# A change to a kernel

A Trainium2 kernel in raw Bass. Each change is traced through the code before it is run; then its result is given, and at the end why.

## The inputs

From the reference program:

~~~python
D_MODEL = 2048
BATCH = 1
SEQ = 256
DEPTH = 2
HEAD_DIM = 64
EPS = 1e-6
NEG = -1e30
A_WIDTH = D_MODEL // 2
A_BLOCKS = 16
A_BLOCK = A_WIDTH // A_BLOCKS
CONV_WIDTH = 4
RG_C = 8.0
B_HEADS = (D_MODEL // 2) // HEAD_DIM
B_WIDTH = B_HEADS * HEAD_DIM
DILATION_PAIRS = ((128, 1), (512, 4), (2048, 16))
EVEN_IN = 2 * A_WIDTH + 3 * B_WIDTH
EVEN_MIX = A_WIDTH + B_WIDTH
C_HEADS = D_MODEL // (2 * HEAD_DIM)
C_QK = HEAD_DIM
C_V = 2 * HEAD_DIM
ODD_IN = C_HEADS * (4 * C_QK + C_V)
ODD_MIX = C_HEADS * C_V
Q_BLOCK = 128
ROPE_THETA = 500000.0
ROT_DIM = HEAD_DIM // 4
D_FF = -(-8 * D_MODEL // (3 * 256)) * 256
N_EVEN = (DEPTH + 1) // 2
N_ODD = DEPTH // 2
kernel_name = "hybrid_rglru_dilated_diffattn_encoder"
~~~

The reference program's inputs, by name, type and shape:

~~~text
x: float32 [1, 256, 2048]
norm_mix_pre: float32 [2, 2048]
norm_mix_post: float32 [2, 2048]
norm_ffn_pre: float32 [2, 2048]
norm_ffn_post: float32 [2, 2048]
ev_w_in: float32 [1, 2048, 5120]
ev_conv_w: float32 [1, 4, 1024]
ev_conv_b: float32 [1, 1024]
ev_w_r: float32 [1, 2, 16, 64, 64]
ev_b_r: float32 [1, 2, 1024]
ev_w_i: float32 [1, 2, 16, 64, 64]
ev_b_i: float32 [1, 2, 1024]
ev_lam: float32 [1, 2, 1024]
ev_w_out: float32 [1, 2048, 2048]
od_w_in: float32 [1, 2048, 6144]
od_lam_q1: float32 [1, 64]
od_lam_k1: float32 [1, 64]
od_lam_q2: float32 [1, 64]
od_lam_k2: float32 [1, 64]
od_subln: float32 [1, 128]
od_w_out: float32 [1, 2048, 2048]
ffn_w_gate: float32 [2, 2048, 5632]
ffn_w_up: float32 [2, 2048, 5632]
ffn_w_down: float32 [2, 5632, 2048]
~~~

## The kernel

This version passes the check below. Parts that the changes do not touch are left out, as marked.

~~~python
import math
from contextlib import ExitStack
import numpy as np
import concourse.bass as bass
from concourse import mybir
F32 = mybir.dt.float32
F32R = mybir.dt.float32r
BF16 = mybir.dt.bfloat16
ALU = mybir.AluOpType
ACT = mybir.ActivationFunctionType
AX = mybir.AxisListType
P = 128
T = 256
NT = T // P
D = 2048
KC = 512
# ... lines 17 to 19 left out
NEG = -1e30
HD = 64
SCALE = HD ** -0.5
ROT = HD // 4
# ... lines 24 to 28 left out
CV = 2 * HD
# ... lines 30 to 40 left out
RG_X = 6
KEYS_SLOT = ((20, 31), (6, 12))
XP = T + CONV - 1
# ... lines 44 to 48 left out
    def __init__(self, kind, b=0, layer=None, slot=None, passes=(0, 3), src=None, what=None, g=0, t=0, c=0, i=0,
                 n=0, u=0, s=0, head=0, head_free=0, v_group=0, evac=None):
        self.kind, self.b, self.layer = kind, b, layer
# ... lines 52 to 61 left out
        self.u, self.n, self.first, self.last, self.layer = u, n, first, last, layer
# ... lines 63 to 67 left out
ENTRIES = ("P1B", "P1A", "d0", "P5A", "d1", "P5B", "P6A", "P6B", "P3B",
# ... lines 69 to 95 left out
        self.layer, self.j, self.index, self.first = layer, j, index, j == 0
# ... lines 97 to 101 left out
        return max(self.u[product + "A"], self.u[product + "B"])
    def down_half(self, j, t):
        h = 2 * len(DOWNS) * self.index + 2 * DOWNS.index(f"d{j}") + t
        return h % BANKS, h // BANKS
def drains(index, k):
    return (2 * len(DOWNS) * (index + 1) + BANKS - 1 - k) // BANKS
def loads_of(body):
    return FIRST_LOADS[len(EARLY):] if body.first else LOADS
class Part:
    def __init__(self, layer=0, tasks=None, bodies=None, tail=None):
        self.layer, self.tasks, self.bodies, self.tail = layer, tasks, bodies, tail
class Tail:
    def __init__(self, e, m):
        self.e, self.m = e, m
def ahead(u, lead):
    return u + 1 + min(lead, 1 + max(u, 0) // 2)
class Plan:
    def __init__(self):
        self.u = self.n = self.e = self.m = self.heads = self.ropes = 0
        self.stats = self.squares = self.updates = self.xm = 0
        self.y_gains, self.y_counts = {"pool": 0, "dve": 0}, {}
        self.source = {}
        self.ready, self.read, self.pt, self.parts = {}, {}, {}, []
        self.stat, self.update, self.squared, self.y_gained = {}, {}, {}, {}
        self.bodies = 0
        self.place, self.after, self.heads_of, self.head_units, self.x_read, self.wholes, self.last_body = {}, {}, [], [], [], {}, []
        self.last_ups = []
    def slot(self, w, kg, n, first, last, **where):
        self.u += 1
        return Slot(self.u - 1, kg, n, first, last, w, **where)
def mixer_slots(plan, layer):
    slots, evacs, b = [], {}, 2 * layer
    def unit(w, kg, cb, region, first, last):
        slots.append(plan.slot(w, kg, plan.n, first, last, cb=cb, region=region, layer=layer))
        plan.n += last
    if layer == 0:
        order = ([("xr", g, 2 + g) for g in range(2)] + [("gate", g, g) for g in range(2)]
                 + [(w, g, 4 + 2 * i + g) for g in range(2) for i, w in enumerate("qkv")])
        groups, w_in, w_out = 2, "ev_in", "ev_out"
    else:
        columns = {"q": 0, "k": 4, "v": 8}
        order = [(w, g, columns[w] + g) for g in range(4) for w in ("qkv" if g else "qvk")]
        groups, w_in, w_out = 4, "od_in", "od_out"
    def put(slot, front=False, **what):
        task = Task(layer=layer, b=b, **what)
        slots[slot].post.insert(0, task) if front else slots[slot].post.append(task)
        return task
    for kg in range(NC):
        for i, (_, _, cb) in enumerate(order[:2]):
            slots.append(plan.slot(w_in, kg, plan.n + i, kg == 0, kg == NC - 1, cb=cb, region="h", layer=layer))
    plan.n += 2
    for i, (what, g, cb) in enumerate(order):
        if i < 2:
            s = len(slots) - 2 + i
        else:
            for kg in range(NC):
                unit(w_in, kg, cb, "h", kg == 0, kg == NC - 1)
            s = len(slots) - 1
        head_free = plan.heads + HEADS_OF_GROUP * (g - 1) if g >= 2 else 0
        evacs[what, g] = put(s, kind="evac", what=what, g=g, n=slots[s].n, u=slots[s].u, s=s, head_free=head_free)
        if what in ("q", "k"):
            evacs[what, g].rope = plan.ropes
            plan.ropes += NT
    n_in = len(slots)
    for kg in range(NC):
        for cb in range(NC):
            unit(w_out, kg, cb, "y", True, True)
    for (what, g), evac in evacs.items():
        if what != "v":
            for t in range(NT):
                if (what, g) == ("xr", 0):
                    slots[evac.s + 1].mid.append(Task("T", b, layer, src=what, g=g, t=t, evac=evac))
                else:
                    put(evac.s + 1 + (what in ("q", "k")), kind="T", src=what, g=g, t=t, evac=evac)
    starts = [evacs["v", g].s + 1 + 2 * (layer == 0 and g == 0) for g in range(groups)]
    if layer == 1:
        starts[0] = evacs["k", 0].s + 3
    for s in range(len(slots)):
        for kind, lag in (("s0", 0), ("pt", 1), ("pv", 2), ("s", 0)):
            for g, start in enumerate(starts):
                i = s - start - lag
                if 0 <= i < HEADS_OF_GROUP:
                    task = put(s, kind=kind, g=g, i=i, n=plan.heads + HEADS_OF_GROUP * g + i, v_group=evacs["v", g].n)
                    if kind == "pt" and layer == 1:
                        slots[s].early.append(Task("difference", n=task.n))
    for g, start in enumerate(starts):
        kg = g + 2 if layer == 0 else g
        last_head = plan.heads + HEADS_OF_GROUP * (g + 1) - 1
        if layer == 1:
            put(start + HEADS_OF_GROUP + 1, kind="heads", g=g)
            slots[start + HEADS_OF_GROUP + 2].early.append(Task("heads_scale", g=g))
        for t in range(NT):
            s = n_in if kg == 2 else start + HEADS_OF_GROUP + 2
            if layer == 1 and g < groups - 1:
                s += 1
            task = Task("T", b, layer, src="tok", g=kg, t=t, head=last_head)
            slots[s].post.insert(t if kg == 2 else len(slots[s].post), task)
    plan.heads += HEADS_OF_GROUP * groups
    if layer == 0:
        slot_of = [(12, 17, 21, 25)[i // 2] + 2 * (i % 2) for i in range(AT)]
        for i, s in enumerate(slot_of):
            put(RG_FIRST + i, kind="rg_conv", i=i)
            put(s, kind="rg_gates", i=i)
# ... lines 205 to 218 left out
        put(s, kind="zero_keys", i=i)
# ... lines 220 to 256 left out
def boundary_tasks(b):
    return (lambda c, t: Task("update", b, c=c, t=t), lambda c, t: Task("T", b, src="x", g=c, t=t),
# ... lines 259 to 270 left out
        return next(i for i, task in enumerate(tasks) if task.kind == kind and task.u == u)
# ... lines 272 to 279 left out
def boundary(b, before, after):
    update, turn, square = boundary_tasks(b)
    add, y_square, rms_y, y_gain = y_tasks(b)
    s0, s1, s2, s3 = before
    a0, a1, a2, a3, a4, a5 = after
    u = s0.u
    tasks = half(s0, 0, [hi(u + 3)]) + half(s0, 1) + half(s1, 0, [lo(u + 2)], [hi(u + 4), add(s0, 1)])
    tasks += half(s1, 1, [], [lo(u + 3)]) + [add(s1, 0), y_square(s1, 0), hi(u + 5), add(s0, 0)] + half(s2, 0)
    tasks += [y_gain(1, 0, "dve"), lo(u + 4), add(s2, 0)] + half(s3, 0, [y_square(s0, 0)], [y_gain(0, 0, "dve")])
    tasks += [y_square(s2, 0), add(s3, 0), y_square(s3, 0), y_gain(2, 0), rms_y(0)] + half(s2, 1, [], [add(s1, 1)])
    tasks += [y_square(s0, 1), update(0, 0), add(s2, 1), hi(u + 6), lo(u + 5)]
# ... lines 291 to 303 left out
def last_boundary(b, before):
    update, turn, square = boundary_tasks(b)
    add, y_square, rms_y, y_gain = y_tasks(b)
    s0, s1, s2, s3 = before
    u = s0.u
    tasks = half(s0, 0) + [hi(u + 3), lo(u + 2)] + half(s1, 0) + [add(s0, 0), y_square(s0, 0), y_gain(0, 0)]
    tasks += half(s2, 0) + [add(s1, 0), y_square(s1, 0), y_gain(1, 0)] + half(s0, 1)
    tasks += [add(s2, 0), y_square(s2, 0), y_gain(2, 0), lo(u + 3), add(s0, 1), y_square(s0, 1), y_gain(0, 1)]
# ... lines 312 to 316 left out
    tasks += [update(3, 1), Task("store", c=3, n=1, t=1)]
    return tasks
def with_early_loads(tasks, body):
    ready = max(i for i, task in enumerate(tasks)
                if task.kind == "y_gain" and task.what == "pool" or task.kind == "T" and task.g == 1 and task.t == 1)
    early = [Task("early_load", src=body, what=name) for name in EARLY[:2]]
    return tasks[:ready + 1] + early + tasks[ready + 1:]
def number(plan, tasks):
    for task in tasks:
        if task.kind == "T":
            task.e = plan.e
            plan.e += 1
            if task.src != "x":
                plan.read["tok" if task.src == "tok" else "stage", task.t] = task.e
            key = {"x": ("x", task.b), "tok": ("y", task.layer)}.get(task.src, (task.src, task.layer))
            plan.ready[(*key, task.g, task.t)] = task.e
            plan.source[(*key, task.g, task.t)] = task
            if task.src == "tok":
                task.m = plan.m
                plan.m += 1
            if task.src == "x":
                task.m = plan.xm
                task.update = plan.update.get((task.b, task.g, task.t))
                plan.xm += KT
        elif task.kind == "pt":
            task.e = plan.e
            plan.e += 1
            plan.pt[task.n] = task.e
        elif task.kind in ("rms_x", "rms_y"):
            task.stat, task.sq = plan.stats, plan.squares
            plan.stat[task.kind, task.b, task.t] = plan.stats
            plan.stats += 1
        elif task.kind in ("square", "y_square"):
            task.sq, task.update = plan.squares, plan.update.get((task.b, task.c, task.t))
            task.stat = plan.stat.get(("rms_x", task.b - 1, 0))
            plan.squares += 1
            if task.kind == "y_square":
                plan.squared[task.b, task.slot.cb, task.t] = plan.squares
        elif task.kind == "y_gain":
            task.sq, task.gained = plan.squared[task.b, task.c, task.t], plan.y_gains[task.what]
            plan.y_gained[task.b, task.c, task.t] = task.what, plan.y_gains[task.what]
            plan.y_gains[task.what] += 1
            plan.y_counts[task.b] = dict(plan.y_gains)
        if task.kind in ("evac", "silu"):
            task.stat = plan.stat["rms_x", task.b, 0]
        if task.kind == "update":
            if task.b:
                task.stat, task.update = plan.stat["rms_y", task.b, task.t], plan.updates
# ... lines 365 to 367 left out
        if task.kind in ("evac", "update", "pv", "s", "silu", "gate_up"):
            task.tok_free = [plan.read.get(("tok", t)) for t in range(NT)]
            task.stage_free = [plan.read.get(("stage", t)) for t in range(NT)]
        if task.kind == "s":
            task.prev_pt = plan.pt.get(task.n - 1)
# ... lines 373 to 385 left out
def make_plan():
    plan, before = Plan(), None
    for layer in range(2):
        slots = mixer_slots(plan, layer)
        plan.heads_of.append(plan.heads)
# ... lines 391 to 398 left out
        bodies = [Body(layer, j, plan.bodies + j, plan.u + len(ENTRIES) * j, 0, 0, n_gate)
                  for j in range(NF - 1)]
        for body, after in zip(bodies, bodies[1:]):
            body.next, after.prev = after, body
        plan.head_units.append([slot.u for slot in head])
        plan.last_ups.append(head[-1].u)
        plan.bodies += NF - 1
        plan.last_body.append(plan.bodies - 1)
# ... lines 407 to 410 left out
        tasks = (start + run(slots[n_start:-NC]) + with_early_loads(boundary(2 * layer + 1, slots[-NC:], head[:-2]), bodies[0]) + head_end(head[-2:], bodies[0]))
# ... lines 412 to 415 left out
        turns = [task for task in tasks if task.kind == "T" and task.src == "x" and task.b == b]
        plan.x_read.append((max(task.sq for task in tasks if task.kind == "square" and task.b == b) + 1,
                            max(task.e for task in turns) + 1))
        for task in turns:
            if task.g >= 2:
                plan.wholes[task.e] = len(plan.wholes) + 1
        plan.parts.append(Part(layer, tasks=tasks))
        for j in range(NF - 1):
            body = bodies[j]
# ... lines 425 to 427 left out
        plan.parts.append(Part(layer, bodies=bodies, tail=Tail(plan.e, plan.m)))
# ... lines 429 to 433 left out
        before = [plan.slot("down", 0, plan.n - NC + cb, True, True, cb=cb, region="y", layer=layer) for cb in range(NC)]
# ... lines 435 to 439 left out
    plan.parts.append(Part(tasks=tasks))
# ... lines 441 to 445 left out
def place_loads(plan):
# ... lines 447 to 450 left out
        plan.place[key] = Place(buf, count[buf], [wait[:2] for wait in free[buf]])
# ... lines 452 to 465 left out
    for part in plan.parts:
        for task in part.tasks or ():
# ... lines 468 to 471 left out
        for t in range(NT if part.bodies else 0):
            free[SPILLED + t] = ((("spill", t), part.layer, part.bodies[0].base - 1),)
        for body in part.bodies or ():
# ... lines 475 to 478 left out
        if part.bodies:
            for buf in (POST_GAIN, SPILLED, SPILLED + 1):
                plan.after[part.layer, buf] = [wait[:2] for wait in free[buf]]
def trunk(nc, x, norm_mix_pre, norm_mix_post, norm_ffn_pre, norm_ffn_post,
# ... lines 483 to 485 left out
    plan = make_plan()
# ... lines 487 to 490 left out
    with ExitStack() as ctx:
        def sb(name, shape, dt=F32):
            return ctx.enter_context(nc.sbuf_tensor(name, shape, dt))
        def sem(name):
            return ctx.enter_context(nc.semaphore(name))
# ... lines 496 to 500 left out
        h_hi = sb("h_hi", [P, D // P, T], F32R)
        h_lo = sb("h_lo", [P, D // P, T], F32R)
        y_hi = sb("y_hi", [P, 2 * KT, T], F32R)
        y_lo = sb("y_lo", [P, 2 * KT, T], F32R)
        tok = sb("tok", [P, NT, KC])
        stage = sb("stage", [P, NT, KC])
        with ExitStack() as attention:
            vb = [attention.enter_context(nc.sbuf_tensor(f"vb{i}", [P, NT, KC], F32)) for i in range(2)]
            kz = attention.enter_context(nc.sbuf_tensor("kz", [P, KT, 2, T], F32))
# ... lines 510 to 512 left out
        queries = sb("queries", [P, 2, KT, T])
        prob = sb("prob", [P, 2, T])
        probT = sb("probT", [P, 2, T])
        packed = probT[:, 0, 0:P]
        logc = sb("logc", [P, NT, T])
# ... lines 518 to 522 left out
        rot = sb("rot", [P, 2, KC // HD, ROT])
# ... lines 524 to 528 left out
        rgx = sb("rgx", [P, (RG_X - 2) * T])
# ... lines 530 to 534 left out
        left_hi = {"S1A": y_hi[:, KT:2 * KT, 0:P], "S2A": y_hi[:, KT:2 * KT, P:T], "S3B": h_hi[:, 0:KT, P:T], "S4B": h_hi[:, 2 * KT:3 * KT, P:T]}
        left_lo = {"S1A": y_lo[:, KT:2 * KT, 0:P], "S2A": y_lo[:, KT:2 * KT, P:T], "S3B": h_lo[:, 0:KT, P:T], "S4B": h_lo[:, 2 * KT:3 * KT, P:T]}
# ... lines 537 to 539 left out
        spare = [prob[:, :, :].rearrange("p a b -> p (a b)"), probT[:, :, :].rearrange("p a b -> p (a b)"), rgx[:, 0:KC], rgx[:, KC:2 * KC]]
# ... lines 541 to 543 left out
        xrT = gx[:, 0:AT * XP].rearrange("p (i t) -> p i t", i=AT)
        rg_w = [gq[:, 512 * i:512 * (i + 1)].rearrange("p (g f) -> p g f", g=4) for i in range(2)]
        rg_x = [gq[:, 1024 + T * i:1024 + T * (i + 1)] for i in range(2)]
        rg_x += [rgx[:, T * i:T * (i + 1)] for i in range(RG_X - 2)]
        rg_h = gq[:, 1536:2048].rearrange("p (d t) -> p d t", d=2)
        flat = yacc[:, :, :].rearrange("p t d -> p (t d)")
        halves = [flat[:, 2048 + 512 * i:2560 + 512 * i] for i in range(4)]
        for flat_buf in (qT[1][:, :, :].rearrange("p k t -> p (k t)"), kz_flat[:, KT * T:2 * KT * T]):
            halves += [flat_buf[:, 0:512], flat_buf[:, 512:1024]]
        halves = [part.rearrange("p (d t) -> p d t", d=2) for part in halves]
        rg_r, rg_i, rg_a, rg_t = [[halves[i], halves[4 + i]] for i in range(4)]
        xT = flat.rearrange("p (k t) -> p k t", k=D // P)
        geluT = flat[:, 0:AT * T].rearrange("p (i t) -> p i t", i=AT)
        ss_y, ss_x = small[:, 0:8].rearrange("p (t c) -> p t c", t=2), small[:, 8:16].rearrange("p (t c) -> p t c", t=2)
        var_y, var_x, rstd_y, rstd_x = small[:, 16:18], small[:, 18:20], small[:, 20:22], small[:, 22:24]
        mx, nmx = small[:, 24:26], small[:, 26:28]
        den = [small[:, 28 + 2 * i:30 + 2 * i] for i in range(2)]
        rden = small[:, 32:34]
        nlam, lam_e, lam_s = small[:, 34:35], small[:, 36:38], small[:, 38:40]
        sub_ss, sub_var, sub_r = small[:, 40:48], small[:, 48:56], small[:, 56:64]
        minus_half = small[:, 64:72]
# ... lines 565 to 572 stand in the diff
        xT_in = [None] + [sem(f"xT_in{c}") for c in range(1, NC)]
        x0_hi = sem("x0_hi")
        xT_hi = sem("xT_hi")
        xT_lo = sem("xT_lo")
        first_hi = sem("first_hi")
        first_lo = sem("first_lo")
        hi_done = sem("hi_done")
        lo_done = sem("lo_done")
        half_done = sem("half_done")
        unit_done = sem("unit_done")
        acc_free = [[sem(f"acc_free{i}{t}") for t in range(NT)] for i in range(2)]
        tp_done = sem("tp_done")
        tp_free = [sem(f"tp_free{i}") for i in range(2)]
        t_hi = sem("t_hi")
        x_in = [sem(f"x_in{c}") for c in range(NC)]
        ident_in = sem("ident_in")
        par_in = sem("par_in")
        gain_in = sem("gain_in")
        pre_in = sem("pre_in")
        x_hi = sem("x_hi")
        rgw_in = [sem(f"rgw_in{i}") for i in range(2)]
# ... lines 594 to 603 left out
        s_done = sem("s_done")
        max_part = sem("max_part")
        nmx_done = sem("nmx_done")
        s_free = sem("s_free")
        exp_done = sem("exp_done")
        att_part = sem("att_part")
        att_done = sem("att_done")
        pv_done = sem("pv_done")
# ... lines 612 to 617 left out
        o_done = sem("o_done")
# ... lines 619 to 649 left out
        corner, upper = [bank[:, :, :].rearrange("p a b -> p (a b)") for bank in (sc, pv)]
# ... lines 651 to 657 left out
        block = ctx.enter_context(nc.Block())
# ... lines 659 to 678 left out
        def region_of(task):
            t = task.t
            if task.src == "x" or task.g >= 2:
                kt = KT * (task.g if task.src == "x" else task.g - 2)
                return [b[:, kt:kt + KT, t * P:(t + 1) * P] for b in (h_hi, h_lo)]
            return [b[:, KT * task.g:KT * (task.g + 1), t * P:(t + 1) * P] for b in (y_hi, y_lo)]
        def input_tile(e, k):
            bank = tp[e % 2] if k < KT // 2 else (sc, pv)[e % 2][:, :, :].rearrange("p a (b c) -> p (a b) c", b=2)
            return bank[:, k, :]
        @block.sync
        def _(sp):
# ... lines 690 to 718 left out
            def input_chunk(c):
                cols = slice(c * KC, (c + 1) * KC)
                sp.dma_start(xs[:, :, cols], x_rows[:, :, cols]).then_inc(x_in[c], 16)
            def input_T(c):
                tiles = slice(c * KT, (c + 1) * KT)
                sp.dma_start(xT[:, tiles, :], x_T.rearrange("(k p) t -> p k t", p=P)[:, tiles, :]).then_inc(xT_in[c], 16)
            def load_parameters():
# ... lines 726 to 731 left out
                for i, src in enumerate((od_lam_q1, od_lam_k1, od_lam_q2, od_lam_k2)):
                    sp.dma_start(lqk[:, HD * i:HD * (i + 1)], src[0].partition_broadcast(P)).then_inc(par_in, 16)
# ... lines 734 to 736 left out
            def recurrence_weights(i):
                for j, w in enumerate((ev_w_r, ev_w_i)):
                    for half in range(2):
                        p0 = HD * half
                        sp.dma_start(rg_w[i % 2][p0:p0 + HD, 2 * j:2 * j + 2, p0:p0 + HD],
# ... lines 742 to 752 left out
            def block_load(body, name):
                cols, rows = slice((body.j + 1) * KC, (body.j + 2) * KC), slice(body.j * KC, (body.j + 1) * KC)
                k = int(name[1])
                if name[0] == "d":
                    src = weights["down"][body.layer][rows, k * KC:(k + 1) * KC]
# ... lines 758 to 760 left out
            def load_slot(slot):
                block = NF - 1 if slot.w == "down" else slot.kg
                rows = slice(block * KC, (block + 1) * KC)
                src = weights[slot.w][slot.layer][rows, slot.cb * KC:(slot.cb + 1) * KC]
# ... lines 765 to 772 left out
            def task_of(task):
# ... lines 774 to 800 left out
                elif task.kind == "store":
                    cols = slice(task.c * KC, (task.c + task.n) * KC)
                    sp.wait_ge(upd_done, plan.update[4, task.c + task.n - 1, task.t] + 1)
                    sp.dma_start(out_rows[:, task.t, cols], xs[:, task.t, cols]).then_inc(stored, 16)
            for part in plan.parts:
# ... lines 806 to 809 left out
                for body in part.bodies:
# ... lines 811 to 814 left out
        def _(act):
            def tile_hi(kt):
                act.activation(h_hi[:, kt, :], xT[:, kt, :], ACT.Copy, scale=pre[:, 0, kt:kt + 1]).then_inc(xT_hi, 1)
# ... lines 818 to 827 left out
            def chunk_hi(c):
                act.wait_ge(xT_in[c], 16)
                for kt in range(c * KT, (c + 1) * KT):
                    tile_hi(kt)
# ... lines 832 to 860 left out
            def evac(task):
                slot, n = task.n % 2, task.n
                for t in range(NT):
# ... lines 864 to 866 left out
                    if task.what == "v":
                        if task.head_free:
                            act.wait_ge(o_done, task.head_free)
# ... lines 870 to 875 left out
                    act.activation(dst, acc[slot][t][:, :], func, scale=rstd_x[:, t:t + 1]).then_inc(acc_free[slot][t], 1)
            def input_hi(task):
                act.wait_ge(tp_done, task.e + 1)
                dst = region_of(task)[0]
                for k in range(KT):
                    kt = KT * task.g + k
                    act.activation(dst[:, k, :], input_tile(task.e, k), ACT.Copy,
                                   scale=pre[:, task.b, kt:kt + 1]).then_inc(x_hi, 1)
                    if k % 2 and task.e in plan.wholes:
                        for j in (k - 1, k):
                            kt = KT * task.g + j
                            ins = act.activation(yacc[:, task.t, kt * P:(kt + 1) * P], input_tile(task.e, j), ACT.Copy,
                                                 scale=pre[:, task.b, kt:kt + 1])
                        ins.then_inc(whole_done, 1)
            def transposed(task):
# ... lines 891 to 902 left out
                else:
                    if task.evac.head_free:
                        act.wait_ge(o_done, task.evac.head_free)
# ... lines 906 to 908 left out
                        keys_transposed(task)
                        return
                    dst = qT[task.g % 2][:, :, t0:t0 + P]
                act.activation(dst, tp[task.e % 2][:, :, :], ACT.Copy).then_inc(tp_free[task.e % 2], 1)
            def keys_transposed(task):
                t0, src = task.t * P, tp[task.e % 2]
                act.wait_ge(keys_zero, 2 * task.layer + min(task.g, 1) + 1)
                for m in range(2):
                    rows = slice(HD * m, HD * (m + 1))
                    ins = act.activation(keys[task.g % 2][rows, :, m, t0:t0 + P], src[rows, :, :], ACT.Copy)
                ins.then_inc(tp_free[task.e % 2], 1)
            def softmax(task):
                n = task.n
                act.wait_ge(nmx_done, n + 1)
                if n >= 2:
                    act.wait_ge(o_done, n - 1)
                if task.layer == 0:
                    for t in range(NT):
                        ins = act.activation(prob[:, t, :], prob[:, t, :], ACT.Exp, scale=SCALE, bias=nmx[:, t:t + 1],
                                             accum_out=den[n % 2][:, t:t + 1])
                    ins.then_inc(exp_done, 1)
# ... lines 930 to 936 stand in the diff
                n = task.n
                act.wait_ge(tp_done, task.e + 1)
                if n:
                    act.wait_ge(pv_done, n)
                flat_tp = tp[task.e % 2][:, :, :].rearrange("p a b -> p (a b)")
                flat_pt = probT[:, :, :].rearrange("p a b -> p (a b)")
                cols = 2 * T if task.layer == 0 else T
                act.activation(flat_pt[:, 0:cols], flat_tp[:, 0:cols], ACT.Copy).then_inc(tp_free[task.e % 2], 1)
            def values(task):
                if task.layer == 1:
                    hd, t = task.i // 2, task.i % 2
                    act.wait_ge(o_done, task.n + 1)
                    if task.n > 16:
                        act.wait_ge(sub_sq, task.n - 16)
                    if task.i == 0 and task.g:
                        act.wait_ge(sub_var_done, task.g)
                    act.activation(probT[:, 1, 0:CV], tok[:, t, hd * CV:(hd + 1) * CV], ACT.Square,
                                   accum_out=sub_ss[:, task.i:task.i + 1]).then_inc(sub_sq, 1)
            def parameters(i):
                if i == 0:
                    act.wait_ge(par_T, 1)
                    act.activation(par[:, :], sc[:, :, :].rearrange("p a b -> p (a b)")[:, 0:PAR], ACT.Copy).then_inc(par_sb, 1)
                elif i == 1:
                    act.wait_ge(prep_v, 1)
                    act.activation(poly[:, 0, :], poly[:, 1, :], ACT.Exp, scale=-1.0).then_inc(prep_a, 1)
                    act.wait_ge(prep_v, 4)
                    act.activation(lam_e, lam_s, ACT.Exp).then_inc(prep_a, 1)
            def gates(i):
# ... lines 965 to 970 left out
                for d in range(2):
                    col = AT * d + i
                    act.activation(r[:, d, :], sc[:, d, :], ACT.Tanh, scale=0.5, bias=par[:, C_BR + col:C_BR + col + 1]).then_inc(rg_act, 1)
                    act.activation(gate_i[:, d, :], pv[:, d, :], ACT.Tanh, scale=0.5, bias=par[:, C_BI + col:C_BI + col + 1]).then_inc(rg_act, 1)
                act.wait_ge(rg_act, RG_ACT * i + 4)
                for d in range(2):
                    col = AT * d + i
                    act.activation(a[:, d, :], r[:, d, :], ACT.Exp, scale=hc[:, 1, col:col + 1], bias=hc[:, 1, col:col + 1]).then_inc(rg_act, 1)
                    act.activation(tanh[:, d, :], r[:, d, :], ACT.Tanh, scale=hc[:, 0, col:col + 1], bias=hc[:, 0, col:col + 1]).then_inc(rg_act, 1)
# ... lines 980 to 986 left out
            def task_of(task):
                if task.kind == "T":
# ... lines 989 to 1008 left out
                elif task.kind == "pt":
                    prob_transposed(task)
                elif task.kind == "pv":
# ... lines 1012 to 1018 left out
            def silu(n, u, free):
                for t in range(NT):
                    wait_product(act, u, t)
                    free(t)
                    act.activation(stage[:, t, :], acc[n % 2][t][:, :], ACT.Silu, scale=rstd_x[:, t:t + 1]).then_inc(acc_free[n % 2][t], 1)
# ... lines 1024 to 1026 left out
            def left_high(name, layer):
# ... lines 1028 to 1030 left out
                act.activation(left_hi[name], spare_of[name].rearrange("p (k c) -> p k c", k=KT), ACT.Copy,
                               scale=-1.0 if name[:2] == "S2" else 1.0).then_inc(left_hi_done, 1)
# ... lines 1033 to 1051 left out
            def silu_part(body, t):
# ... lines 1053 to 1057 left out
                act.activation(stage[:, t, :], corner if t else gate_low, ACT.Silu, scale=rstd_x[:, t:t + 1]).then_inc(silu_done[t], 1)
# ... lines 1059 to 1166 left out
            for part in plan.parts:
# ... lines 1168 to 1171 left out
                first_block(part.bodies[0])
                for body in part.bodies[1:]:
                    block(body)
                unload(part.bodies[-1], 2, 0)
                unload(part.bodies[-1], 2, 1)
# ... lines 1177 to 1179 left out
        def _(pe):
            def warm_up():
                pe.wait_ge(zero_done, 2)
                for _ in range(WARM_UP):
                    pe.matmul(acc[1][1][:, 0:T], gq[:, 0:P], gq[:, 0:T], start=True, stop=True)
            def tile_unit(slot):
                u, n = slot.u, slot.n
                for k in range(KT):
                    for j, (a, w) in enumerate(((1, w_hi[u]), (1, w_lo[u]), (0, w_hi[u]))):
# ... lines 1189 to 1192 left out
                        kt = KT * slot.kg + k
                        if u % 2 == 0 and j == 0:
                            pe.wait_ge(*((xT_hi, kt) if kt else (x0_hi, 1)))
                        if u % 2 == 0 and j == 2:
                            pe.wait_ge(xT_lo, kt + 1)
                        for t in range(NT):
                            mm = pe.matmul(acc[n][t][:, :], operand(slot.lhs, a, k, t), w[:, k, :],
                                           start=slot.first and k == 0 and j == 0, stop=False)
                            if k == KT - 1 and j == 2:
                                mm.then_inc(unit_done if t else half_done, 1)
            def product(u, n, lhs, first, last, t, passes=(0, 3), high=None, low=None):
                hi_tile, lo_tile = w_hi[u % HI], w_lo[u % LO]
                for j in range(*passes):
# ... lines 1206 to 1216 left out
                    for k in range(KT):
                        mm = pe.matmul(acc[n % 2][t][:, :], operand(lhs, a, k, t), w[:, k, :],
                                       start=first and k == 0 and j == 0, stop=last and k == KT - 1 and j == 2)
                if passes[1] == 3:
                    mm.then_inc(unit_done if t else half_done, 1)
            def single(u, bank, a_hi, a_lo, start, stop, continues):
                hi_tile, lo_tile = w_hi[u % HI], w_lo[u % LO]
                pe.wait_ge(hi_done, u + 1)
                for j, (a, w) in enumerate(((a_hi, hi_tile), (a_hi, lo_tile), (a_lo, hi_tile))):
                    if j == 1:
                        pe.wait_ge(lo_done, u + 1)
                    for k in range(KT):
                        mm = pe.matmul(bank, a[:, k, :], w[:, k, :], start=start and k == 0 and j == 0, stop=stop and k == KT - 1 and j == 2,
                                       skip_group_check=continues)
                        if k == 0 and j == 0:
                            mm.then_inc(half_done, 1)
                mm.then_inc(unit_done, 1)
            def rows(kg, t):
                return [b[:, kg * KT:(kg + 1) * KT, t * P:(t + 1) * P] for b in (h_hi, h_lo)]
            def transposes(e, pieces):
                if e >= 2:
                    pe.wait_ge(tp_free[e % 2], e // 2)
                for dst, src in pieces:
                    ins = pe.transpose(dst, src, ident[:, :])
                ins.then_inc(tp_done, 1)
            def quarter(e, src, t):
                return [(tp[e % 2][:, k, :], src[:, t, k * P:(k + 1) * P]) for k in range(KT)]
            def task_of(task):
# ... lines 1245 to 1263 left out
                elif task.kind == "T":
# ... lines 1265 to 1269 left out
                    elif task.src == "tok":
                        if task.layer == 0:
                            pe.wait_ge(o_done, task.head + 1)
# ... lines 1273 to 1287 left out
                elif task.kind == "par" and task.i == 0:
                    pe.wait_ge(ident_in, 16)
                    pe.wait_ge(par_in, 16 * 12)
                    pe.transpose(sc[:, :, :].rearrange("p a b -> p (a b)")[:, 0:PAR], packed[0:PAR, :], ident[0:PAR, 0:PAR]).then_inc(par_T, 1)
                elif task.kind == "rg_gates":
                    i = task.i
                    pe.wait_ge(conv_done, i + 1)
                    pe.wait_ge(rgw_in[i % 2], 64 * (i // 2 + 1))
                    if i == 0:
                        pe.wait_ge(par_sb, 1)
                    else:
                        pe.wait_ge(rg_act, RG_ACT * (i - 1) + 4)
                    for j, bank in enumerate((sc, pv)):
                        for d in range(2):
                            mm = pe.matmul(bank[:, d, :], rg_w[i % 2][:, 2 * j + d, :], rg_x[i % RG_X], start=True, stop=True)
                    mm.then_inc(gates_done, 1)
                elif task.kind == "s0":
                    n = task.n
                    if n > 16:
                        pe.wait_ge(exp_done, n)
                    elif n:
                        pe.wait_ge(s_free, n)
                    else:
                        pe.wait_ge(rg_act, RG_ACT * (AT - 1) + 4)
                    if task.i == 0:
                        for src in "qk":
                            for t in range(NT):
                                wait_event(pe, plan.ready[src, task.layer, task.g, t])
                    q, k, kt = qT[task.g % 2], keys[task.g % 2], task.i // 2
                    if task.layer == 0:
                        for t in range(NT):
                            mm = pe.matmul(sc[:, t, :], q[:, kt, t * P:(t + 1) * P], k[:, kt, task.i % 2, :],
# ... lines 1320 to 1327 stand in the diff
                        pe.wait_ge(exp_done, task.n + 1)
                        flat_tp = tp[task.e % 2][:, :, :].rearrange("p a b -> p (a b)")
                        transposes(task.e, [(flat_tp[:, j * T + t * P:j * T + (t + 1) * P], prob[:, t, j * P:(j + 1) * P])
                                            for j in range(2) for t in range(NT)])
                    else:
                        pe.wait_ge(att_done, task.n - 16 + 1)
                        transposes(task.e, [(tp[task.e % 2][:, j, :], prob[:, 0, j * P:(j + 1) * P]) for j in range(2)])
                elif task.kind == "pv":
                    n = task.n
                    wait_event(pe, plan.pt[n])
                    if n:
                        pe.wait_ge(o_done, n)
                    if task.i == 0:
                        for t in range(NT):
                            wait_acc(pe, task.v_group, t)
                    v = vb[task.g % 2]
                    if task.layer == 0:
                        for t in range(NT):
                            for j in range(2):
                                mm = pe.matmul(pv[:, 0, t * HD:(t + 1) * HD], probT[:, j, t * P:(t + 1) * P],
                                               v[:, j, task.i * HD:(task.i + 1) * HD], start=j == 0, stop=j == 1)
                    else:
                        flat_pt, hd = probT[:, 0, :], task.i // 2
                        for j in range(2):
                            mm = pe.matmul(pv[:, 0, 0:CV], flat_pt[:, j * P:(j + 1) * P], v[:, j, hd * CV:(hd + 1) * CV],
                                           start=j == 0, stop=j == 1)
                    mm.then_inc(pv_done, 1)
            warm_up()
            for part in plan.parts:
                if part.tasks:
                    for task in part.tasks:
                        task_of(task)
                    continue
                def down_operand(e, t, ready):
                    pe.wait_ge(*ready)
                    transposes(e + t, quarter(e + t, tok, t))
                def quarter_product(body, name):
# ... lines 1365 to 1367 left out
                    if name[:2] == "P1":
# ... lines 1369 to 1372 left out
                        bank, a, start = corner, rows(first, 0), opens
                    elif name[:2] == "P2":
                        if opens:
                            pe.wait_ge(copied["P1"], body.index + 1)
                        bank, a, start = gate_low, rows(second, 0), False
# ... lines 1378 to 1385 left out
                    elif name[:2] == "P4":
                        if opens:
                            pe.wait_ge(copied["P7"], body.index + 1)
                        bank, a, start = corner, rows(second, 1), False
# ... lines 1390 to 1402 left out
                def down(body, j):
                    u = body.u[f"d{j}"]
                    hi_tile, lo_tile = w_hi[u % HI], w_lo[u % LO]
                    for t in range(NT):
# ... lines 1407 to 1415 left out
                        for i, (a, w) in enumerate(((y_hi, hi_tile), (y_hi, lo_tile), (y_lo, hi_tile))):
# ... lines 1417 to 1420 left out
                            for kt in range(KT):
                                mm = pe.matmul(down_banks[k], a[:, kt, t * P:(t + 1) * P], w[:, kt, :],
                                               start=body.first and i == 0 and kt == 0, stop=i == 2 and kt == KT - 1,
                                               skip_group_check=not body.first)
                        mm.then_inc(unit_done if t else half_done, 1)
# ... lines 1426 to 1472 left out
                first_block(part.bodies[0])
                for body in part.bodies[1:]:
                    block(body)
                for t in range(NT):
                    down_operand(part.tail.e, t, (tok_ready[t], part.bodies[-1].index + 1))
        @block.vector
        def _(dve):
            def tile_lo(kt):
                dve.wait_ge(*((xT_hi, kt) if kt else (x0_hi, 1)))
                dve.scalar_tensor_tensor(h_lo[:, kt, :], xT[:, kt, :], pre[:, 0, kt:kt + 1], h_hi[:, kt, :].bitcast(F32),
# ... lines 1483 to 1494 left out
            def chunk_lo(c):
                for kt in range(c * KT, (c + 1) * KT):
                    tile_lo(kt)
# ... lines 1498 to 1516 left out
            def left_total(name, layer):
# ... lines 1518 to 1543 left out
                if name[:2] == "S1":
                    ins = dve.tensor_tensor(s1, s1, s3, ALU.subtract)
                elif name[:2] == "S3":
                    ins = dve.tensor_tensor(s3, s2, s3, ALU.subtract)
                elif name[:2] == "S2":
                    ins = dve.tensor_tensor(s2, s1, s2, ALU.add)
                else:
                    ins = dve.tensor_tensor(s4, s2, s4, ALU.subtract)
                ins.then_inc(left_sum, 1)
# ... lines 1553 to 1559 left out
            def input_lo(task):
                hi_ap, lo_ap = region_of(task)
                for k in range(KT):
                    kt = KT * task.g + k
# ... lines 1564 to 1566 left out
                    ins = dve.scalar_tensor_tensor(lo_ap[:, k, :], input_tile(task.e, k), pre[:, task.b, kt:kt + 1],
                                                   hi_ap[:, k, :].bitcast(F32), ALU.mult, ALU.subtract)
                ins.then_inc(tp_free[task.e % 2], 1)
            def mean(task):
# ... lines 1571 to 1577 left out
                dve.tensor_reduce(var, sums, AX.X, ALU.add).then_inc(var_part, 1)
                dve.wait_ge(var_part, task.stat + 1)
                dve.tensor_scalar(var, var, 1.0 / D, EPS, ALU.mult, ALU.add).then_inc(var_done, 1)
            def update(task):
# ... lines 1582 to 1587 left out
                cols = slice(task.c * KC, (task.c + 1) * KC)
# ... lines 1589 to 1591 left out
            def y_gain(task):
                dve.wait_ge(sq_done, task.sq)
                dve.wait_ge(gain_in, 16 * task.b)
                cols = slice(task.c * KC, (task.c + 1) * KC)
                y = yacc[:, task.t, cols]
                dve.tensor_tensor(y, y, post_gain[:, cols], ALU.mult).then_inc(yg_dve, 1)
            def add_output(n, u, cb, start, t):
                wait_product(dve, u, t)
                y, a = yacc[:, t, cb * KC:(cb + 1) * KC], acc[n % 2][t][:, :]
                if start:
                    dve.tensor_copy(y, a).then_inc(acc_free[n % 2][t], 1)
                else:
                    dve.tensor_tensor(y, a, y, ALU.add).then_inc(acc_free[n % 2][t], 1)
            def softmax(task):
                n = task.n
                dve.wait_ge(s_done, n + 1)
                if n:
                    dve.wait_ge(exp_done, n)
                if task.layer == 0:
                    if n:
                        dve.wait_ge(tp_done, task.prev_pt + 1)
                    for t in range(NT):
                        ins = dve.tensor_tensor_reduce(prob[:, t, :], sc[:, t, :], logc[:, t, :], 1.0, 3.0 * NEG,
                                                       ALU.add, ALU.max, mx[:, t:t + 1])
# ... lines 1616 to 1622 stand in the diff
                n, k = task.n, 3 * (task.n - 16)
                dve.wait_ge(exp_done, n + 1)
                if k:
                    dve.wait_ge(att_done, n - 16)
                dve.reciprocal(rden, den[n % 2]).then_inc(att_part, 1)
                dve.wait_ge(att_part, k + 1)
                dve.tensor_tensor(rden[:, 1:2], rden[:, 1:2], nlam, ALU.mult).then_inc(att_part, 1)
                dve.tensor_scalar(prob[:, 0, :], prob[:, 0, :], rden[:, 0:1], None, ALU.mult).then_inc(att_part, 1)
                dve.wait_ge(att_part, k + 3)
                dve.scalar_tensor_tensor(prob[:, 0, :], prob[:, 1, :], rden[:, 1:2], prob[:, 0, :], ALU.mult, ALU.add).then_inc(att_done, 1)
            def values(task):
                n = task.n
                dve.wait_ge(pv_done, n + 1)
                for t in range(NT):
                    if task.i == 0 and task.tok_free[t] is not None:
                        dve.wait_ge(tp_done, task.tok_free[t] + 1)
                if task.layer == 0:
                    if n:
                        dve.wait_ge(o_done, n)
                    dve.reciprocal(rden, den[n % 2]).then_inc(rden_done, 1)
                    dve.wait_ge(rden_done, n + 1)
                    for t in range(NT):
                        ins = dve.tensor_scalar(tok[:, t, task.i * HD:(task.i + 1) * HD], pv[:, 0, t * HD:(t + 1) * HD],
                                                rden[:, t:t + 1], None, ALU.mult)
                    ins.then_inc(o_done, 1)
                else:
                    hd, t = task.i // 2, task.i % 2
                    dve.tensor_copy(tok[:, t, hd * CV:(hd + 1) * CV], pv[:, 0, 0:CV]).then_inc(o_done, 1)
# ... lines 1651 to 1655 left out
            def heads_scale(g):
                dve.wait_ge(sub_rstd, g + 1)
                for i in range(HEADS_OF_GROUP):
                    o = tok[:, i % 2, i // 2 * CV:(i // 2 + 1) * CV]
                    ins = dve.scalar_tensor_tensor(o, o, sub_r[:, i:i + 1], sub_gain[:, :], ALU.mult, ALU.mult)
                ins.then_inc(heads_done, 1)
# ... lines 1662 to 1688 left out
            def task_of(task):
                if task.kind == "T":
# ... lines 1691 to 1728 left out
                elif task.kind == "heads":
                    heads_mean(task.g)
                elif task.kind == "pv":
# ... lines 1732 to 1741 left out
            def prep(ins):
                ins.then_inc(prep_v, 1)
                v[0] += 1
                dve.wait_ge(prep_v, v[0])
            def parameters(i):
                lam = par[:, C_LAM:C_LAM + 2 * AT]
                e, s, z, q = poly[:, 0, :], poly[:, 1, :], poly[:, 2, :], poly[:, 3, :]
                if i == 0:
# ... lines 1750 to 1752 left out
                    for j in range(2):
                        prep(dve.tensor_tensor_reduce(prob[:, j, 0:HD], lqk[:, 2 * HD * j:2 * HD * j + HD],
                                                      lqk[:, 2 * HD * j + HD:2 * HD * (j + 1)], 1.0, 0.0, ALU.mult, ALU.add,
# ... lines 1756 to 1873 left out
            for section in plan.parts:
# ... lines 1875 to 1878 left out
                first_block(section.bodies[0])
                for body in section.bodies[1:]:
                    block(body)
                gated(section.bodies[-1], 0)
                gated(section.bodies[-1], 1)
# ... lines 1884 to 1886 left out
        def _(pool):
# ... lines 1888 to 1897 left out
            def y_gain(task):
                pool.wait_ge(sq_done, task.sq)
                pool.wait_ge(gain_in, 16 * task.b)
                cols = slice(task.c * KC, (task.c + 1) * KC)
                y = yacc[:, task.t, cols]
                pool.tensor_tensor(y, y, post_gain[:, cols], ALU.mult).then_inc(yg_pool, 1)
            def rotate(task):
                for t in range(NT):
# ... lines 1906 to 1912 left out
                    heads = stage[:, t, :].rearrange("p (h e) -> p h e", e=HD)
                    h2 = ROT // 2
                    table = ropes[:, t, :].rearrange("p (o e) -> p o e", o=1)
                    def per_head(a, b):
                        return table[:, :, a:b].broadcast_to([P, KC // HD, b - a])
                    pool.tensor_tensor(rot[:, 0], heads[:, :, 0:ROT], per_head(0, ROT), ALU.mult).then_inc(rope_part, 1)
                    pool.tensor_tensor(rot[:, 1, :, 0:h2], heads[:, :, h2:ROT], per_head(ROT, ROT + h2), ALU.mult).then_inc(rope_part, 1)
                    pool.tensor_tensor(rot[:, 1, :, h2:ROT], heads[:, :, 0:h2], per_head(ROT + h2, 2 * ROT), ALU.mult).then_inc(rope_part, 1)
                    pool.wait_ge(rope_part, k + 3)
                    pool.tensor_tensor(heads[:, :, 0:ROT], rot[:, 0], rot[:, 1], ALU.add).then_inc(rope_done, 1)
            def convolve(i):
# ... lines 1924 to 1934 left out
                tmp, x_i = prob[:, 1, :], rg_x[i % RG_X]
                def tap(j, dst):
# ... lines 1937 to 1939 left out
                    pool.tensor_scalar(dst, xrT[:, i, j:j + T], *args).then_inc(conv_part, 1)
# ... lines 1941 to 1955 left out
            def task_of(task):
# ... lines 1957 to 1966 left out
                elif task.kind == "heads":
# ... lines 1968 to 1972 left out
            pool.memset(xrT[:, :, CONV // 2 + T:XP], 0.0).then_inc(zero_done, 1)
# ... lines 1974 to 1987 left out
            for section in plan.parts:
                for task in section.tasks or ():
                    task_of(task)
                for body in section.bodies or ():
# ... lines 1992 to 1995 left out
def log_counts():
    pairs = ((128, 1), (512, 4), (2048, 16))
    t, k = np.meshgrid(np.arange(T), np.arange(T), indexing="ij")
    count = sum(((t - k) % d == 0) & (abs(t - k) <= w // 2) for w, d in pairs)
    return np.where(count > 0, np.log(np.maximum(count, 1)) / SCALE, NEG).astype(np.float32)
def rope_tables():
    inv = np.float32(500000.0) ** (-np.arange(0, ROT, 2, dtype=np.float32) / np.float32(ROT))
    angle = (np.arange(T, dtype=np.float32)[:, None] * inv[None, :]).astype(np.float32)
# ... lines 2004 to 2008 left out
def kernel(**inputs):
# ... lines 2010 to 2018 left out
    arrays["x_T"] = np.ascontiguousarray(arrays["x"][0].T)
# ... lines 2020 to 2025 left out
~~~

## The check

Each version is built for the chip and then run in the instruction-level simulator with its race detector on. The run must end, and the outputs must be finite and agree with the reference within bounds. A version can fail by a data race, a semaphore race, a deadlock, NaN or inf, wrong values, a read of memory that it has not written, or a refusal by the build. The simulator fills memory that was never written with NaN and refuses most reads of bytes that still belong to an earlier tile.

## Change 1, to the kernel above

~~~diff
--- before.py
+++ after.py
@@ -565,8 +565,9 @@
         nrstd = [small[:, 72 + 2 * i:74 + 2 * i] for i in range(2)]
         acc = [[ctx.enter_context(nc.psum_tensor(f"acc{i}{t}", [P, KC], F32)) for t in range(NT)] for i in range(2)]
         tp = [ctx.enter_context(nc.psum_tensor(f"tp{i}", [P, KT, P], F32)) for i in range(2)]
-        sc = ctx.enter_context(nc.psum_tensor("sc", [P, 2, T], F32))
-        pv = ctx.enter_context(nc.psum_tensor("pv", [P, 2, T], F32))
+        heads = ctx.enter_context(nc.psum_tensor("heads", [P, 4, T], F32))
+        sc, pv = heads[:, 0:2, :], heads[:, 2:4, :]
+        scores = heads[:, 0::3, :]
         landed = [sem(f"landed{i}") for i in range(BLOCK_RAW)]
         first_landed = [[sem(f"first_landed{u}{k}") for k in range(KT - 1)] for u in range(TILE_UNITS)]
         x0_in = [sem(f"x0_in{k}") for k in range(KT)]
@@ -930,7 +931,7 @@
                 else:
                     act.wait_ge(tp_done, task.prev_pt + 1)
                     for m in range(2):
-                        ins = act.activation(prob[:, m, :], sc[:, m, :], ACT.Exp, scale=SCALE, bias=nmx[:, m:m + 1],
+                        ins = act.activation(prob[:, m, :], scores[:, m, :], ACT.Exp, scale=SCALE, bias=nmx[:, m:m + 1],
                                              accum_out=den[n % 2][:, m:m + 1])
                     ins.then_inc(exp_done, 1)
             def prob_transposed(task):
@@ -1320,8 +1321,10 @@
                                            start=True, stop=True)
                     else:
                         t = task.i % 2
-                        mm = pe.matmul(sc[:, :, :].rearrange("p m t -> p (m t)"), q[:, kt, t * P:(t + 1) * P],
-                                       k[:, kt, :, :].rearrange("p m t -> p (m t)"), start=True, stop=True)
+                        for m in range(2):
+                            rows = slice(m * HD, (m + 1) * HD)
+                            mm = pe.matmul(scores[:, m, :], q[rows, kt, t * P:(t + 1) * P], k[rows, kt, m, :],
+                                           start=True, stop=True)
                     mm.then_inc(s_done, 1)
                 elif task.kind == "pt":
                     if task.layer == 0:
@@ -1616,7 +1619,7 @@
                     ins.then_inc(s_free, 1)
                     dve.wait_ge(s_free, n + 1)
                 else:
-                    dve.tensor_reduce(mx, sc[:, :, :], AX.X, ALU.max).then_inc(max_part, 1)
+                    dve.tensor_reduce(mx, scores, AX.X, ALU.max).then_inc(max_part, 1)
                     dve.wait_ge(max_part, n - 16 + 1)
                 dve.tensor_scalar(nmx, mx, -SCALE, None, ALU.mult).then_inc(nmx_done, 1)
             def difference(task):
~~~

### Trace

1. The diff, hunk by hunk.
 - Allocation: `sc` and `pv`, two tensors of `[P, 2, T]`, become views of one `heads` of `[P, 4, T]`. `scores = heads[:, 0::3, :]` picks indices 0 and 3.
 - ACT layer-1 exponential: `sc[:, m, :]` becomes `scores[:, m, :]`.
 - PE layer-1 `s0`: one 128-row matmul of 512 columns becomes two 64-row matmuls of 256 columns, into `scores[:, 0, :]` and `scores[:, 1, :]`.
 - DVE layer-1 maximum: `sc[:, :, :]` becomes `scores`.

2. Space and placement. `heads` has 4*256*4 = 4096 bytes per partition, two banks. Four `acc` banks, two `tp` banks and these two make eight. Index 0 is bytes 0-1023 of the sc bank, index 2 bytes 0-1023 of the pv bank, and index 3 bytes 1024-2047 of the pv bank. Each matmul output has 1024 bytes and stays in one bank. Later uses (`input_tile`, `corner`, `upper`, gates) slice the views to the same shapes. The local `heads` in `rotate` does not touch the new name.

3. Do the 64-row products give the same values? `keys_transposed` writes `keys[...][rows, :, m, ...]` with `rows = slice(HD * m, HD * (m + 1))`, and `keys_zero` covers the other half. For m=0 the contraction over rows 64-127 multiplied zeros, for m=1 that over rows 0-63. Dropping those rows keeps each sum. Both operands start at partition 0 or 64, legal row positions. Values stand.

4. Do the two row tiles collide? The Trainium skill's PSUM page says that TensorE writes from different row tiles into one bank collide. Here m=0 goes to the sc bank and m=1 to the pv bank. One increment follows the second matmul; the skill says matmuls complete in program order, so `s_done` covers both.

5. Does `start=True` of one product damage the other? Head n's m=1 score sits in columns 256-511 of the pv bank; the later pv(n-2) writes columns 0-127 and clears bits, not data. Scores need no accumulation. The two pv matmuls (j=0, 1) are adjacent on PE, so no score start falls between them.

6. The new sharing is of a bank: `pv[:, 0, 0:CV]` and `scores[:, 1, :]` are disjoint bytes of one bank in the same quadrants. The PSUM page says that a TensorE write and another engine's read on one bank and quadrant collide even at disjoint columns. Each such pair needs an order.

7. Reads of scores against pv writes, middle trip n=20. The slot holds s0(20), pt(19), pv(18), s(20). DVE runs `values(18)`, which waits `pv_done` 19, then `softmax(20)`, so the maximum follows pv(18). ACT's exponential follows `nmx_done` 21. PE's next pv-bank write, s0(21), waits `exp_done` 21. These close.

8. End of a group, n=23. No s0 follows immediately. The slot after has pt(23), then pv(22). pt(23) waits `att_done` 8, which follows `exp_done` 24. The exponential of head 23 is over before pv(22). Closed.

9. Scores write against the DVE copy of pv, middle trip: s0(20) waits `exp_done` 20, the exponential of head 19. ACT's `softmax(19)` waited `o_done` 18, so `values(17)` is finished. The most recent pv before s0(20) is pv(17). Closed within a group.

10. The same pair where a group begins. Layer-1 slots: q0 and v0 take 0-7, k0 8-11, so `starts[0]` = 11+3 = 14. q1 takes 12-15, k1 16-19, v1 20-23, so `starts[1]` = 24. Group 0 has heads 16-23, its s0 in slots 14-21 and its pv in 16-23. So pv(23) is in slot 23 and s0(24) in slot 24.

11. What does s0(24) wait for? `exp_done` 24 means that head 23's exponential ended. That needed `o_done` 22, which covers values up to head 21. pv(23) itself waited `o_done` 23, which covers head 22. `values(23)` raises `o_done` to 24, and s0(24) does not wait for that. The q1 and k1 readiness waits concern transposes put at slots 17 and 21, before pv(23). The `tok` transpose of group 0, which depends on the head outputs, goes to start+10+1 = slot 25, after s0(24).

12. Does the product of slot 24 supply the order? It begins q2 in the accumulator that k1 used, whose evacuation by ACT belongs to slot 19. Its `hi_done` and `lo_done` waits name splits made ahead: `boundary` shows `lo(u + 2)` ahead of its slot. The exact place of that split against `values(23)` in this stretch lies in lines left out. If it precedes slot 23's post tasks, no edge arises; a distance of only one slot could give one. By duration alone, 24 matmuls of 512 columns stand between pv(23) and s0(24), which makes actual overlap unlikely but is no order.

13. In the old code s0(24) wrote only the sc bank, and the pv bank was next written by pv(24), which waits `o_done` 24. The missing edge therefore matters only with m=1 in the pv bank.

14. Later groups. `starts[2]` = 36: pv(31) is in slot 33, the `tok` transpose of group 1 in slot 35, before s0(32) in slot 36. That transpose follows finished heads, so `values(31)` is ordered. Group 3 is the same. First head, n=16: `s_free` 16 covers the reads of sc by the layer-0 maxima. The layer-0 outputs in pv were scaled by DVE into `tok`, which PE transposed after `o_done` in its program order. Only head 24 stays open.

15. Weighing. Values, space and row-tile placement hold. The one place found is the PE write of `scores[:, 1, :]` for head 24 against DVE's `tensor_copy` from `pv[:, 0, 0:CV]` for head 23, in one bank with no printed wait between them. The expected first failure is a PSUM bank conflict there; a left-out split order or a detector that looks only at bytes or actual time would let the version pass.

Verdict before the run: it fails with a data race (chance of passing: 42 in 100).

### Result

The version failed with a data race.

~~~text
PsumBankConflict: PSUM bank conflict (core 0): PE WRITE(heads) and the earlier DVE READ(heads) both use PSUM bank 7, partitions 0-31, and nothing orders them: the earlier instruction is DVE instruction #865 and engine PE is only synchronized with DVE instructions through #863.
Prior Instruction I-20110 : DVE TensorCopy wait:S[pv_done]>=24 out=[dt.float32@tok_set+896:[[1024, 128], [1, 128]]] in=[dt.float32@heads_set+512:[[1024, 128], [1, 128]]]  update:S[o_done]++1
Current Instruction I-12366 :  PE Matmult out=[dt.float32@heads_set+768:[[1024, 128], [1, 256]]] in=[dt.float32@kz_set+131328:[[2048, 64], [1, 256]], dt.float32@queries_set+132096:[[2048, 64], [1, 128]]] start_tensor_calc=True stop_tensor_calc=True tile_size=(64, 128) tile_position=(64, 0)  update:S[s_done]++1
~~~

## Trying a fix

Steps 10 and 11 found it: the PE Matmult at `heads_set+768` is `scores[:, 1, :]` of head 24, and DVE #865, after `pv_done` 24, is `values(23)`. PE is synchronized only through #863. The first score write of a group needs `o_done` at `n`.

~~~diff
--- before.py
+++ after.py
@@ -1322,4 +1322,6 @@
                     else:
                         t = task.i % 2
+                        if task.i == 0:
+                            pe.wait_ge(o_done, n)
                         for m in range(2):
                             rows = slice(m * HD, (m + 1) * HD)
~~~

For head 24 the wait names the increment of `values(23)`, so the copy ends before PE writes the bank. `values(23)` needs only `pv(23)`, already issued, so no deadlock is expected. At heads 16, 32 and 40 the awaited outputs also come from earlier slots. Inside a group, `exp_done` keeps the order of step 9. The remaining risk is a bank conflict in later code that this error hid. Chance of passing: 88 in 100.

The patched version passed the check.

The run confirms that the added wait closes the reported order, with no deadlock and no bank conflict behind it; the patched version was not run on a chip. It cures the fault and keeps both row tiles. It also holds back the m=0 write, whose `sc` bank did not need the order. The same line covers head 40; no run tested that head alone.

## Why change 1 failed

The PSUM page of the Trainium skill states the rule: a TensorE write and a VectorE read of one bank and quadrant collide even at disjoint columns, with wrong data possible, so a chip is exposed whenever the two overlap; not run there. Before the change, layer-1 scores stayed in the `sc` bank, and the next pv-bank write, pv(24), carried its own wait on `o_done`.

The trace in hindsight. Step 11 decided it: "s0(24) does not wait for that".

Step 14 is false at "Group 3 is the same". Group 2 has kg=2, so its `tok` transposes go to `n_in` plus 1, slot 49, after s0(40) in slot 48; they do not order `values(39)`. "Only head 24 stays open" therefore lacks support: head 40 has no printed closing wait, and any split that orders it lies in left-out lines. The patched version orders it by `o_done` 40.

Step 12 rested on left-out split lines. The result settles that doubt for head 24: no split ordered the copy. It settles too that for this PE write and DVE read in PSUM the checker works by bank, not by bytes.

To carry over. When a product moves into a PSUM bank that another already uses, check that each access there is ordered against every access of the other tenant by a different engine in the same quadrant, reads against reads included, above all at the first head of every group, working out each group's transpose slot separately.
